# Transformer block: stick-breaking plus latent attention, then gated convolutional feed-forward

A Trainium2 kernel in Tile, and a series of changes to it. Each change is traced through the code, then its result is given.

The kernel splits activations and weights into high and low parts, and `three` sums three TensorE products per block into one of the eight banks of `pp`. `x_chunk` and `gen_v(0)` run interleaved, then four head pairs of stick-breaking attention and eight latent-attention heads fill `mix`, with Python generators placing projection work between score and output steps. `gen_wo_sb` leaves eight partial output sums in `y_sb`; after `pool_stack.close()` the pool `fp` is opened on the bytes of `at` for the rest of the output projection and the feed-forward loop. Tags with a fixed number of slots, together with generated semaphores, order DMA, TensorE, ScalarE, VectorE and GpSimd; a tile's slot is released only after all its accesses.

## The inputs

The reference program's inputs, by name, type and shape:

~~~text
x: float32 [1, 512, 2048]
positions: int32 [1, 512]
g_attn_pre: float32 [1, 2048]
w_in: float32 [1, 2048, 3904]
g_cq: float32 [1, 512]
w_uq: float32 [1, 512, 1536]
g_ckv: float32 [1, 256]
w_ukv: float32 [1, 256, 2048]
g_out_sb: float32 [1, 1024]
g_out_mla: float32 [1, 1024]
w_o: float32 [1, 2048, 2048]
g_attn_post: float32 [1, 2048]
g_ffn_pre: float32 [1, 2048]
w_up: float32 [1, 2048, 11264]
conv_w: float32 [1, 3, 11264]
conv_b: float32 [1, 11264]
w_down: float32 [1, 5632, 2048]
g_ffn_post: float32 [1, 2048]
~~~

## The kernel

This version passes the check below.

~~~python
import math
from contextlib import ExitStack
import concourse.bass as bass
import concourse.tile as tile
from concourse import mybir
from concourse._compat import with_exitstack
from concourse.masks import make_identity
F32 = mybir.dt.float32
R32 = mybir.dt.float32r
BF16 = mybir.dt.bfloat16
I32 = mybir.dt.int32
AF = mybir.ActivationFunctionType
ALU = mybir.AluOpType
AX = mybir.AxisListType
PSUM = bass.MemoryType.PSUM
P = 128
S = 512
NT = S // P
DM = 2048
NK = DM // P
SBW = 1024
QR = 512
KVR = 256
DFF = 5632
NFF = DFF // P
EPS = 1e-6
NEG = -1e30
SB_SCALE = 128 ** -0.5
MLA_SCALE = 192 ** -0.5
FC = 4
G_ATTN, G_CQ, G_CKV, G_SB, G_MLA, G_FFN, C_INVF, C_SGN, NG = 0, 16, 20, 22, 30, 38, 54, 55, 56
NU = 2 * NFF
MAGIC = 1.5 * 2.0 ** 23
TWO_PI = 2.0 * math.pi
def _parts(x):
    a = math.floor(x * 32 + 0.5) / 32
    b = math.floor((x - a) * 2.0 ** 18 + 0.5) / 2.0 ** 18
    return a, b, x - a - b
@with_exitstack
def hymba_block(ctx, tc, x, positions, vecs, taps, w_in, w_uq, w_ukv, w_o, g_attn_post, w_up, w_down,
                g_ffn_post, out):
    nc = tc.nc
    te, ve, sc, po, sy = nc.tensor, nc.vector, nc.scalar, nc.gpsimd, nc.sync
    const = ctx.enter_context(tc.tile_pool(name="const", bufs=1))
    hp = ctx.enter_context(tc.tile_pool(name="hp", bufs=4))
    wp = ctx.enter_context(tc.tile_pool(name="wp", bufs=4))
    sm = ctx.enter_context(tc.tile_pool(name="sm", bufs=8))
    pp = ctx.enter_context(tc.tile_pool(name="pp", bufs=8, space=PSUM))
    def bank():
        return pp.tile([P, 512], F32, tag="ps", name="ps")
    def f(t):
        return t.bitcast(F32)
    ident = const.tile([P, P], F32, name="ident")
    make_identity(nc, ident)
    identb = const.tile([P, P], BF16, name="identb")
    po.tensor_copy(identb, ident)
    ones = const.tile([P, P], F32, name="ones")
    po.memset(ones, 1.0)
    sbmask = const.tile([P, P], BF16, name="sbmask")
    po.memset(sbmask, 0.0)
    po.affine_select(out=sbmask, in_=sbmask, pattern=[[1, P]], compare_op=ALU.is_gt, fill=NEG,
                     base=0, channel_multiplier=-1)
    mlamask = const.tile([P, P], BF16, name="mlamask")
    po.memset(mlamask, 0.0)
    po.memset(mlamask[64:128, 0:64], NEG)
    nhalf = const.tile([P, NT], F32, name="nhalf")
    po.memset(nhalf, -0.5)
    halfpi = const.tile([P, 1], F32, name="halfpi")
    po.memset(halfpi, math.pi / 2)
    gv = const.tile([P, NG], F32, name="gv")
    def gcol(base, i):
        return gv[:, base + i:base + i + 1]
    pool_stack = ExitStack()
    vp = ctx.enter_context(tc.tile_pool(name="vp", bufs=8))
    at = pool_stack.enter_context(tc.tile_pool(name="at", bufs=1))
    def new_raw(shape):
        return wp.tile(shape, F32, tag="wr", name="wr", bufs=2)
    def load_w(src, r0, kn, c0, cols):
        raw = new_raw([P, kn, cols])
        sy.dma_start(raw, src[r0:r0 + kn * P, c0:c0 + cols].rearrange("(k p) c -> p k c", p=P))
        hi = wp.tile([P, kn, cols], R32, tag="wh", name="wh")
        sc.copy(hi, raw)
        lo = wp.tile([P, kn, cols], R32, tag="wl", name="wl")
        ve.tensor_tensor(lo, raw, f(hi), ALU.subtract)
        return hi, lo
    def three(ps, lh, ll, rh, rl, start, stop):
        te.matmul(ps, lh, rh, start=start, stop=False)
        te.matmul(ps, lh, rl, start=False, stop=False)
        te.matmul(ps, ll, rh, start=False, stop=stop)
    def rstd_of(ss, n):
        m = sm.tile([P, NT], F32, tag="ms", name="ms")
        ve.tensor_scalar(m, ss, 1.0 / n, EPS, ALU.mult, ALU.add)
        r = sm.tile([P, NT], F32, tag="rs", name="rs", bufs=8)
        po.tensor_tensor(r, m, nhalf, ALU.pow)
        return r
    def col_sums(acc):
        ps = bank()
        for t in range(NT):
            te.matmul(ps[:, t:t + 1], acc[:, t * P:(t + 1) * P], ones[:, 0:1], start=True, stop=True)
        return ps[:, 0:NT]
    def bcast(rs, page):
        ps = bank()
        for t in range(NT):
            d = sm.tile([P, P], F32, tag="diag", name="diag", bufs=2)
            ve.tensor_scalar_mul(d, ident, rs[:, t:t + 1])
            te.matmul(ps[:, t * P:(t + 1) * P], ones, d, start=True, stop=True)
        ve.tensor_copy(page, ps)
        return page
    def new_h():
        return [(hp.tile([P, 4, S], R32, tag="hh", name="hh"), hp.tile([P, 4, S], R32, tag="hl", name="hl"))
                for _ in range(4)]
    def wblock(src, c0, h, nk=NK, cols=None):
        banks = [bank(), bank()]
        for kg in range(NK // 4):
            wh, wl = load_w(src, kg * 512, 4, c0, 256)
            hh, hl = h[kg]
            for kk in range(4):
                for m in range(2):
                    ms = slice(m * P, (m + 1) * P)
                    three(banks[m], wh[:, kk, ms], wl[:, kk, ms], hh[:, kk, :], hl[:, kk, :],
                          kg == 0 and kk == 0, kg == 3 and kk == 3)
        return banks
    def page(tag, bufs, dt=F32):
        return at.tile([P, S], dt, tag=tag, name=tag, bufs=bufs)
    def pg_t(dt=F32):
        return page("t", 2, dt)
    def pg_qk(dt=F32):
        return page("qk", 12, dt)
    def pg_v(dt=F32):
        return vp.tile([P, S], dt, tag="v", name="v")
    def pg_o(dt=F32):
        return page("o", 8, dt)
    def pg_acc(dt=F32):
        return page("acc", 5, dt)
    def pg_at(dt=F32):
        return page("aT", 5, dt)
    sc.dma_start(gv, vecs)
    ssx = sm.tile([P, 4, NT], F32, tag="ssx", name="ssx", bufs=1)
    h = new_h()
    def x_chunk(c):
        xs = []
        for t in range(NT):
            xt = pg_qk() if c < 2 else pg_o()
            sy.dma_start(xt, x[t * P:(t + 1) * P, c * 512:(c + 1) * 512])
            xs.append(xt)
        for kk in range(4):
            k = 4 * c + kk
            ps = bank()
            for t in range(NT):
                te.transpose(ps[:, t * P:(t + 1) * P], xs[t][:, kk * P:(kk + 1) * P], ident)
            hh, hl = h[c]
            sc.activation(hh[:, kk, :], ps, AF.Copy, scale=gcol(G_ATTN, k))
            ve.scalar_tensor_tensor(hl[:, kk, :], ps, gcol(G_ATTN, k), f(hh[:, kk, :]), ALU.mult, ALU.subtract)
        return xs
    def x_squares(c, xs):
        for t in range(NT):
            junk = pg_qk()
            sc.activation(junk, xs[t], AF.Square, accum_out=ssx[:, c, t:t + 1])
    def run(gen, us=None):
        done = 0.0
        for cost in gen:
            done += cost
            if us is not None and done >= us:
                return
    def chain(*gens):
        for g in gens:
            yield from g
    def split(src, hi, lo):
        sc.copy(hi, src)
        ve.tensor_tensor(lo, src, f(hi), ALU.subtract)
    def scaled(ps, bc):
        t = pg_t()
        ve.tensor_tensor(t, ps, bc, ALU.mult)
        return t
    def parts(src, pgf):
        hi, lo = pgf(R32), pgf(R32)
        split(src, hi, lo)
        return hi, lo
    def wgen(src, c0, banks):
        for kg in range(NK // 4):
            wh, wl = load_w(src, kg * 512, 4, c0, 256)
            hh, hl = h[kg]
            for kk in range(4):
                for m in range(2):
                    ms = slice(m * P, (m + 1) * P)
                    three(banks[m], wh[:, kk, ms], wl[:, kk, ms], hh[:, kk, :], hl[:, kk, :],
                          kg == 0 and kk == 0, kg == 3 and kk == 3)
                yield 1.3
    def transposes(a):
        bA, bB, bC = bank(), bank(), bank()
        for j in (3, 2, 1, 0):
            for b in range(j + 1):
                dst = {3: bA[:, b * P:(b + 1) * P], 2: bB[:, b * P:(b + 1) * P], 1: bC[:, b * P:(b + 1) * P],
                       0: bB[:, 384:512]}[j]
                te.transpose(dst, a(b, j), ident)
        hl = []
        for bk, n in ((bA, 512), (bB, 512), (bC, 256)):
            if n == 256:
                both = pg_at(R32)
                hi, lo = both[:, 0:256], both[:, 256:512]
            else:
                hi, lo = pg_at(R32), pg_at(R32)
            sc.copy(hi, bk[:, :n])
            ve.tensor_tensor(lo, bk[:, :n], f(hi), ALU.subtract)
            hl.append((hi, lo))
        return hl
    def weigh(hl, vget):
        o = bank()
        for j, g, c0, n in ((3, 0, 0, 512), (2, 1, 0, 384), (1, 2, 0, 256), (0, 1, 384, 128)):
            vh, vl = vget(j)
            hi, lo = hl[g]
            three(o[:, 0:n], vh, vl, hi[:, c0:c0 + n], lo[:, c0:c0 + n], j == 3, j == 0)
        return o
    def scores(b, dst, pairs, mask, diag):
        k0 = min(b, 2) * P
        first = True
        for (qh, ql, kh, kl) in pairs:
            qs = slice(b * P, (b + 1) * P)
            three(dst, qh[:, qs], ql[:, qs], kh[:, k0:S], kl[:, k0:S], first, False)
            first = False
        te.matmul(diag, identb, mask, start=False, stop=True)
    def all_scores(pairs, mask):
        z0, z1, z23 = bank(), bank(), bank()
        scores(0, z0, pairs, mask, z0[:, 0:128])
        scores(1, z1[:, 0:384], pairs, mask, z1[:, 0:128])
        scores(2, z23[:, 0:256], pairs, mask, z23[:, 0:128])
        scores(3, z23[:, 256:512], pairs, mask, z23[:, 384:512])
        return ((z0, 0, 512), (z1, 0, 384), (z23, 0, 256), (z23, 384, 512))
    def aget(a0, a1, a23):
        def get(b, j):
            if b == 0:
                return a0[:, j * P:(j + 1) * P]
            if b == 1:
                return a1[:, (j - 1) * P:j * P]
            if b == 2:
                return a23[:, (j - 2) * P:(j - 1) * P]
            return a23[:, 384:512]
        return get
    def add_sq(acc, src):
        if acc is None:
            acc = pg_acc()
            sc.activation(acc, src, AF.Square)
            return acc
        q = page("sq", 1)
        sc.activation(q, src, AF.Square)
        po.tensor_tensor(acc, acc, q, ALU.add)
        return acc
    v_sb = {}
    def gen_v(vb):
        banks = [bank() for _ in range(NT)]
        for kg in range(NK // 2):
            wh, wl = load_w(w_in, kg * 256, 2, 2 * SBW + vb * 512, 512)
            for kk in range(2):
                k = 2 * kg + kk
                hh, hl = h[k // 4]
                for t in range(NT):
                    ts_ = slice(t * P, (t + 1) * P)
                    three(banks[t], hh[:, k % 4, ts_], hl[:, k % 4, ts_], wh[:, kk, :], wl[:, kk, :],
                          k == 0, k == NK - 1)
                yield 2.6
        v_sb[vb] = []
        for t in range(NT):
            hi, lo = pg_v(R32), pg_v(R32)
            sc.activation(hi, banks[t], AF.Copy, scale=rx[:, t:t + 1])
            ve.scalar_tensor_tensor(lo, banks[t], rx[:, t:t + 1], f(hi), ALU.mult, ALU.subtract)
            v_sb[vb].append((hi, lo))
    qk_sb = {}
    def gen_qk(pr):
        banks = [bank(), bank()]
        yield from wgen(w_in, pr * 256, banks)
        q = [parts(b, pg_qk) for b in banks]
        banks = [bank(), bank()]
        yield from wgen(w_in, SBW + pr * 256, banks)
        k = [parts(scaled(b, rx_bc), pg_qk) for b in banks]
        for i in range(2):
            qk_sb[2 * pr + i] = (q[i], k[i])
    o_sb = {}
    acc_sb = None
    def sb_scores(hd):
        q, k = qk_sb.pop(hd)
        regs = all_scores([(*q, *k)], sbmask)
        om = [page("om", 3) for _ in range(3)]
        s = [page("s", 3) for _ in range(3)]
        for b, (z, c0, c1) in enumerate(regs):
            i = min(b, 2)
            sc.activation(om[i][:, c0:c1], z[:, c0:c1], AF.Sigmoid, scale=nsx[:, b:b + 1])
            sc.activation(s[i][:, c0:c1], z[:, c0:c1], AF.Sigmoid, scale=sx[:, b:b + 1])
            ve.tensor_tensor_scan(om[i][:, c0:c1], om[i][:, c0:c1], ones[:, 0:1].broadcast_to([P, c1 - c0]),
                                  1.0, ALU.mult, ALU.mult)
            ve.tensor_tensor(s[i][:, c0 + 1:c1], s[i][:, c0 + 1:c1], om[i][:, c0:c1 - 1], ALU.mult)
        return aget(*s)
    def sb_out(hd, hl):
        nonlocal acc_sb
        hs = slice((hd % 4) * P, (hd % 4 + 1) * P)
        v = v_sb[hd // 4]
        o = weigh(hl, lambda j: (v[j][0][:, hs], v[j][1][:, hs]))
        o_sb[hd] = pg_o()
        ve.tensor_copy(o_sb[hd], o)
        acc_sb = add_sq(acc_sb, o_sb[hd])
    def sb_pair(pr, fill):
        a = sb_scores(2 * pr)
        run(fill, 9.0)
        hl = transposes(a)
        a = sb_scores(2 * pr + 1)
        run(fill, 5.0)
        sb_out(2 * pr, hl)
        run(fill, 5.0)
        hl = transposes(a)
        run(fill, 6.0)
        sb_out(2 * pr + 1, hl)
        run(fill)
    def rope_tables():
        posi = at.tile([P, S], I32, tag="aT", name="posi", bufs=5)
        sc.dma_start(posi, positions.partition_broadcast(P))
        def tmp():
            return pg_at()
        ang, a1, a2 = tmp(), tmp(), tmp()
        ve.tensor_copy(ang, posi)
        ve.tensor_scalar_mul(ang, ang, gcol(C_INVF, 0))
        m12, m22 = MAGIC * 2.0 ** 12, MAGIC * 2.0 ** 22
        ve.tensor_scalar_add(a1, ang, m12)
        ve.tensor_scalar_add(a1, a1, -m12)
        ve.tensor_tensor(ang, ang, a1, ALU.subtract)
        ve.tensor_scalar_add(a2, a1, m22)
        ve.tensor_scalar_add(a2, a2, -m22)
        ve.tensor_tensor(a1, a1, a2, ALU.subtract)
        p1, p2, p3 = _parts(TWO_PI)
        kk = tmp()
        def turns(src, fac):
            ve.tensor_scalar(kk, src, fac, MAGIC, ALU.mult, ALU.add)
            ve.tensor_scalar_add(kk, kk, -MAGIC)
        def reduce(r, terms):
            for s_, c_ in terms:
                ve.scalar_tensor_tensor(r, s_, c_, r, ALU.mult, ALU.add)
        turns(ang, 1.0 / TWO_PI)
        reduce(ang, ((kk, -p1), (kk, -p2), (kk, -p3)))
        tt = tmp()
        for src, unit in ((a1, 2.0 ** 12), (a2, 2.0 ** 22)):
            c = math.remainder(unit, TWO_PI)
            ca, cb, cc = (v / unit for v in _parts(c))
            turns(src, c / unit / TWO_PI)
            ve.tensor_scalar_mul(tt, src, ca)
            reduce(tt, ((kk, -p1), (src, cb), (kk, -p2), (src, cc), (kk, -p3)))
            ve.tensor_tensor(ang, ang, tt, ALU.add)
        turns(ang, 1.0 / TWO_PI)
        reduce(ang, ((kk, -p1), (kk, -p2), (kk, -p3)))
        ve.tensor_scalar(ang, ang, 3.1415925, -3.1415925, ALU.min, ALU.max)
        cos, ssin = page("cos", 1), page("ssin", 1)
        sc.activation(ssin, ang, AF.Sin, scale=gcol(C_SGN, 0))
        ve.scalar_tensor_tensor(tt, ang, -1.0, ang, ALU.mult, ALU.max)
        sc.activation(cos, tt, AF.Sin, bias=halfpi, scale=-1.0)
        return cos, ssin
    lat = {}
    def gen_latent(name, c0, n, gbase, pgf):
        res, acc = [], None
        for blk in range(n // 2):
            banks = [bank(), bank()]
            yield from wgen(w_in, c0 + blk * 256, banks)
            for m, ps in enumerate(banks):
                i = 2 * blk + m
                t = scaled(ps, rx_bc)
                acc = add_sq(acc, t)
                hi, lo = pgf(R32), pgf(R32)
                sc.activation(hi, t, AF.Copy, scale=gcol(gbase, i))
                ve.scalar_tensor_tensor(lo, t, gcol(gbase, i), f(hi), ALU.mult, ALU.subtract)
                res.append((hi, lo))
        lat[name] = res, acc
    def rotate(ps, cs, sn, pgf):
        t, u = pg_t(), pg_t()
        ve.tensor_tensor(t, ps, cs, ALU.mult)
        for qd in range(4):
            src = slice(32 * (qd ^ 1), 32 * (qd ^ 1) + 32)
            ve.tensor_tensor(u[32 * qd:32 * qd + 32, :], ps[src, :], sn[src, :], ALU.mult)
        ve.tensor_tensor(t, t, u, ALU.add)
        return parts(t, pgf)
    def gen_kr():
        c2, s2 = page("om", 3), page("om", 3)
        ve.tensor_tensor(c2, cos, rx_bc, ALU.mult)
        ve.tensor_tensor(s2, ssin, rx_bc, ALU.mult)
        ps = bank()
        for kg in range(2):
            raw = new_raw([P, 8, 64])
            sy.dma_start(raw, w_in[kg * 1024:(kg + 1) * 1024, 3840:3904].rearrange("(k p) c -> p k c", p=P))
            wh = wp.tile([P, 8, 2, 64], R32, tag="wh", name="wh")
            wl = wp.tile([P, 8, 2, 64], R32, tag="wl", name="wl")
            for i in range(2):
                sc.copy(wh[:, :, i, :], raw)
                ve.tensor_tensor(wl[:, :, i, :], raw, f(wh[:, :, i, :]), ALU.subtract)
            for kk in range(8):
                k_ = kg * 8 + kk
                hh, hl = h[k_ // 4]
                three(ps, wh[:, kk], wl[:, kk], hh[:, k_ % 4, :], hl[:, k_ % 4, :], k_ == 0, k_ == NK - 1)
                yield 0.65
        lat["kr"] = rotate(ps, c2, s2, lambda dt: page("kr", 2, dt))
    vgen = gen_v(0)
    for c in range(4):
        xs = x_chunk(c)
        run(vgen, 4 * 2.6 - 0.1)
        x_squares(c, xs)
    ssr = sm.tile([P, NT], F32, tag="ssr", name="ssr", bufs=2)
    ve.tensor_reduce(ssr, ssx.rearrange("p c t -> p t c"), AX.X, ALU.add)
    rx = rstd_of(ssr, DM)
    sx = sm.tile([P, NT], F32, tag="sx", name="sx", bufs=1)
    nsx = sm.tile([P, NT], F32, tag="nsx", name="nsx", bufs=1)
    ve.tensor_scalar_mul(sx, rx, SB_SCALE)
    ve.tensor_scalar_mul(nsx, rx, -SB_SCALE)
    run(vgen)
    rx_bc = bcast(rx, page("rx", 1))
    cos, ssin = rope_tables()
    run(gen_qk(0))
    sb_pair(0, gen_qk(1))
    sb_pair(1, chain(gen_qk(2), gen_v(1)))
    sb_pair(2, gen_qk(3))
    sb_pair(3, chain(gen_latent("cq", 3 * SBW, 4, G_CQ, pg_v), gen_kr()))
    (cq, acc_cq), (krh, krl) = lat["cq"], lat["kr"]
    lkv = gen_latent("ckv", 3 * SBW + QR, 2, G_CKV, lambda dt: page("ckv", 4, dt))
    run(lkv, 6.0)
    rsb = rstd_of(col_sums(acc_sb), SBW)
    rq = rstd_of(col_sums(acc_cq), QR)
    sq_ = sm.tile([P, NT], F32, tag="sx", name="sq_", bufs=1)
    nsq = sm.tile([P, NT], F32, tag="nsx", name="nsq", bufs=1)
    ve.tensor_scalar_mul(sq_, rq, MLA_SCALE)
    ve.tensor_scalar_mul(nsq, rq, -MLA_SCALE)
    run(lkv)
    ckv, acc_ckv = lat["ckv"]
    wm, v_mla, rope_q, qk_mla = {}, {}, {}, {}
    def gen_pair(pr):
        wm[pr] = [load_w(w_ukv, 0, 2, pr * 512, 512)] + [load_w(w_uq, g * 256, 2, pr * 384, 384) for g in range(2)]
        ps = bank()
        for kk in range(4):
            wh, wl = wm[pr][1 + kk // 2]
            three(ps, wh[:, kk % 2, 256:384], wl[:, kk % 2, 256:384], cq[kk][0], cq[kk][1], kk == 0, kk == 3)
            yield 0.65
        rope_q[pr] = rotate(ps, cos, ssin, pg_acc)
    q_mla = {}
    def gen_q(hd):
        pr, e = hd // 2, hd % 2
        cs_ = slice(e * 128, e * 128 + 128)
        ps = bank()
        for kk in range(4):
            wh, wl = wm[pr][1 + kk // 2]
            three(ps, wh[:, kk % 2, cs_], wl[:, kk % 2, cs_], cq[kk][0], cq[kk][1], kk == 0, kk == 3)
            yield 0.65
        q_mla[hd] = parts(ps, pg_qk)
    def gen_k(hd):
        pr, e = hd // 2, hd % 2
        wkh, wkl = wm[pr][0]
        cs_ = slice(e * 256, e * 256 + 128)
        ps = bank()
        for kk in range(2):
            three(ps, wkh[:, kk, cs_], wkl[:, kk, cs_], ckv[kk][0], ckv[kk][1], kk == 0, kk == 1)
            yield 0.65
        qk_mla[hd] = q_mla.pop(hd), parts(scaled(ps, rkv_bc), pg_qk)
    def gen_vm(pr):
        wkh, wkl = wm[pr][0]
        v_mla[pr] = []
        for tp in range(2):
            ps = bank()
            hi, lo = pg_o(R32), pg_o(R32)
            for ti in range(2):
                t = 2 * tp + ti
                ts_ = slice(t * P, (t + 1) * P)
                cs_ = slice(ti * 256, (ti + 1) * 256)
                for kk in range(2):
                    rh = wkh[:, kk, :].rearrange("p (h x) -> p h x", h=2)[:, :, 128:256]
                    rl = wkl[:, kk, :].rearrange("p (h x) -> p h x", h=2)[:, :, 128:256]
                    three(ps[:, cs_], ckv[kk][0][:, ts_], ckv[kk][1][:, ts_], rh, rl, kk == 0, kk == 1)
                    yield 0.33
                sc.activation(hi[:, cs_], ps[:, cs_], AF.Copy, scale=rkv[:, t:t + 1])
                ve.scalar_tensor_tensor(lo[:, cs_], ps[:, cs_], rkv[:, t:t + 1], f(hi[:, cs_]),
                                        ALU.mult, ALU.subtract)
            v_mla[pr].append((hi, lo))
    def mla_scores(hd):
        e = hd % 2
        (qh, ql), (kh, kl) = qk_mla.pop(hd)
        hs = slice(64 * e, 64 * e + 64)
        rh, rl = rope_q[hd // 2]
        regs = all_scores([(qh, ql, kh, kl), (rh[hs], rl[hs], krh[hs], krl[hs])], mlamask)
        mx = sm.tile([P, NT], F32, tag="mx", name="mx", bufs=2)
        for b, (z, c0, c1) in enumerate(regs):
            ve.tensor_reduce(mx[:, b:b + 1], z[:, c0:c1], AX.X, ALU.max)
        nb = sm.tile([P, NT], F32, tag="nb", name="nb", bufs=2)
        ve.tensor_tensor(nb, mx, nsq, ALU.mult)
        den = sm.tile([P, NT], F32, tag="den", name="den", bufs=2)
        p = [page(("om", "s")[e], 3) for _ in range(3)]
        for b, (z, c0, c1) in enumerate(regs):
            sc.activation(p[min(b, 2)][:, c0:c1], z[:, c0:c1], AF.Exp, bias=nb[:, b:b + 1], scale=sq_[:, b:b + 1],
                          accum_out=den[:, b:b + 1])
        rden = sm.tile([P, NT], F32, tag="rden", name="rden", bufs=2)
        ve.reciprocal(rden, den)
        for b, (z, c0, c1) in enumerate(regs):
            pt = p[min(b, 2)][:, c0:c1]
            po.tensor_scalar(pt, pt, rden[:, b:b + 1], 1.0, ALU.mult, ALU.mult)
        return aget(*p)
    acc_mla = None
    def mla_out(hd, hl):
        nonlocal acc_mla
        vv, e = v_mla[hd // 2], hd % 2
        def vs(j):
            c = slice((j % 2) * 256 + e * P, (j % 2) * 256 + (e + 1) * P)
            return vv[j // 2][0][:, c], vv[j // 2][1][:, c]
        o = weigh(hl, vs)
        mh, ml = mix[2 + hd // 4]
        g_ = gcol(G_MLA, hd)
        sc.activation(mh[:, hd % 4, :], o, AF.Copy, scale=g_)
        ve.scalar_tensor_tensor(ml[:, hd % 4, :], o, g_, f(mh[:, hd % 4, :]), ALU.mult, ALU.subtract)
        acc_mla = add_sq(acc_mla, o)
    def gen_next(hd):
        if hd % 2 == 0 and hd < 8:
            yield from gen_pair(hd // 2)
        if hd < 8:
            yield from gen_q(hd)
            yield from gen_k(hd)
    mix = new_h()
    first = chain(gen_pair(0), gen_q(0), gen_q(1))
    run(first, 6 * 0.65 - 0.1)
    rkv = rstd_of(col_sums(acc_ckv), KVR)
    run(first, 4 * 0.65 - 0.1)
    rkv_bc = bcast(rkv, page("rx", 1))
    run(first)
    run(gen_k(0))
    run(gen_vm(0))
    run(gen_k(1))
    a = {0: mla_scores(0)}
    for i in range(8):
        hh, hl = mix[i // 4]
        sc.activation(hh[:, i % 4, :], o_sb[i], AF.Copy, scale=gcol(G_SB, i))
        ve.scalar_tensor_tensor(hl[:, i % 4, :], o_sb[i], gcol(G_SB, i), f(hh[:, i % 4, :]),
                                ALU.mult, ALU.subtract)
    y_sb = {}
    def gen_wo_sb(c):
        ws = [load_w(w_o, kg * 256, 2, c * 512, 512) for kg in range(4)]
        for tp in range(2):
            banks = [bank(), bank()]
            for k_ in range(8):
                mh, ml = mix[k_ // 4]
                wh, wl = ws[k_ // 2]
                for i in range(2):
                    ts_ = slice((2 * tp + i) * P, (2 * tp + i + 1) * P)
                    three(banks[i], mh[:, k_ % 4, ts_], ml[:, k_ % 4, ts_], wh[:, k_ % 2, :], wl[:, k_ % 2, :],
                          k_ == 0, k_ == 7)
                yield 1.3
            for i in range(2):
                t = 2 * tp + i
                y_sb[t, c] = pg_v()
                sc.activation(y_sb[t, c], banks[i], AF.Copy, scale=rsb[:, t:t + 1])
    early = chain(gen_wo_sb(0), gen_wo_sb(1))
    for hd in range(8):
        nxt = gen_next(hd + 2) if hd < 6 else early
        hl = transposes(a.pop(hd))
        if hd + 1 < 8:
            a[hd + 1] = mla_scores(hd + 1)
        run(nxt, 4.0 if hd < 7 else 8.0)
        mla_out(hd, hl)
        run(nxt, None if hd < 6 else 4.0)
        if hd % 2 == 0 and hd < 6:
            run(gen_vm(hd // 2 + 1))
    run(early, 6.0)
    rmla = rstd_of(col_sums(acc_mla), 1024)
    run(early)
    pool_stack.close()
    fp = ctx.enter_context(tc.tile_pool(name="fp", bufs=1))
    def fpage(tag, bufs, dt=F32):
        return fp.tile([P, S], dt, tag=tag, name=tag, bufs=bufs)
    gvc = fp.tile([P, 4 * NU], F32, name="gvc")
    sy.dma_start(gvc, taps)
    y = {(t, c): fpage("y", 8) if c > 1 else y_sb[t, c] for c in range(4) for t in range(NT)}
    x2 = {(t, c): fpage("x2", 16) for c in range(4) for t in range(NT)}
    gb = [fpage("gb", 4) for _ in range(4)]
    for c in range(4):
        sy.dma_start(gb[c], g_attn_post[:, c * 512:(c + 1) * 512].partition_broadcast(P))
    ssy = sm.tile([P, NT, 8], F32, tag="ssy", name="ssy", bufs=2)
    ve.memset(ssy, 0.0)
    def square_sum(t, c, src, slot):
        junk = fpage("A", 3)
        sc.activation(junk[:, :src.shape[-1]], src, AF.Square, accum_out=ssy[:, t, slot:slot + 1])
    for c in range(3):
        for half in range(0 if c == 2 else 1, 2):
            banks = [bank() for _ in range(NT)]
            for kg in range(4):
                wh, wl = load_w(w_o, (half * 8 + kg * 2) * P, 2, c * 512, 512)
                for kk in range(2):
                    k_ = half * 8 + kg * 2 + kk
                    mh, ml = mix[k_ // 4]
                    for t in range(NT):
                        ts_ = slice(t * P, (t + 1) * P)
                        three(banks[t], mh[:, k_ % 4, ts_], ml[:, k_ % 4, ts_], wh[:, kk, :], wl[:, kk, :],
                              kg == 0 and kk == 0, kg == 3 and kk == 1)
            for t in range(NT):
                if half == 0:
                    sc.activation(y[t, c], banks[t], AF.Copy, scale=rsb[:, t:t + 1])
                else:
                    ve.scalar_tensor_tensor(y[t, c], banks[t], rmla[:, t:t + 1], y[t, c],
                                            ALU.mult, ALU.add)
                    square_sum(t, c, y[t, c], c)
                    po.tensor_tensor(y[t, c], y[t, c], gb[c], ALU.mult)
                    sy.dma_start(x2[t, c], x[t * P:(t + 1) * P, c * 512:(c + 1) * 512])
    for t in range(NT):
        sy.dma_start(x2[t, 3], x[t * P:(t + 1) * P, 1536:2048])
    for sub in range(2):
        cs_ = slice(sub * 256, (sub + 1) * 256)
        ws = [load_w(w_o, kg * 512, 4, 1536 + sub * 256, 256) for kg in range(4)]
        for t in range(NT):
            bk = bank()
            ts_ = slice(t * P, (t + 1) * P)
            for half in range(2):
                for ki in range(8):
                    k_ = half * 8 + ki
                    mh, ml = mix[k_ // 4]
                    wh, wl = ws[k_ // 4]
                    three(bk[:, half * 256:(half + 1) * 256], mh[:, k_ % 4, ts_], ml[:, k_ % 4, ts_],
                          wh[:, k_ % 4, :], wl[:, k_ % 4, :], ki == 0, ki == 7)
            yv = y[t, 3][:, cs_]
            sc.activation(yv, bk[:, 0:256], AF.Copy, scale=rsb[:, t:t + 1])
            ve.scalar_tensor_tensor(yv, bk[:, 256:512], rmla[:, t:t + 1], yv, ALU.mult, ALU.add)
            square_sum(t, 3, yv, 3 + sub)
            ve.tensor_tensor(yv, yv, gb[3][:, cs_], ALU.mult)
    h2 = new_h()
    ssx2 = sm.tile([P, NT, 4], F32, tag="ssx2", name="ssx2", bufs=1)
    for t in range(NT):
        s1 = sm.tile([P, 1], F32, tag="s1", name="s1", bufs=4)
        ve.tensor_reduce(s1, ssy[:, t, 0:5], AX.X, ALU.add)
        ve.tensor_scalar(s1, s1, 1.0 / DM, EPS, ALU.mult, ALU.add)
        r1 = sm.tile([P, 1], F32, tag="r1", name="r1", bufs=4)
        po.tensor_tensor(r1, s1, nhalf[:, 0:1], ALU.pow)
        for c in range(4):
            ve.scalar_tensor_tensor(x2[t, c], y[t, c], r1, x2[t, c], ALU.mult, ALU.add)
            ps = bank()
            for kk in range(4):
                te.transpose(ps[:, kk * P:(kk + 1) * P], x2[t, c][:, kk * P:(kk + 1) * P], ident)
            hh, hl = h2[c]
            ts_ = slice(t * P, (t + 1) * P)
            for kk in range(4):
                g_ = gcol(G_FFN, 4 * c + kk)
                sc.activation(hh[:, kk, ts_], ps[:, kk * P:(kk + 1) * P], AF.Copy, scale=g_)
                ve.scalar_tensor_tensor(hl[:, kk, ts_], ps[:, kk * P:(kk + 1) * P], g_, f(hh[:, kk, ts_]),
                                        ALU.mult, ALU.subtract)
        for c in range(4):
            junk = fpage("A", 3)
            sc.activation(junk, x2[t, c], AF.Square, accum_out=ssx2[:, t, c:c + 1])
    ssr = sm.tile([P, NT], F32, tag="ssr", name="ssr", bufs=2)
    ve.tensor_reduce(ssr, ssx2, AX.X, ALU.add)
    r2 = rstd_of(ssr, DM)
    r2_bc = bcast(r2, fpage("r2", 1))
    def conv(ps, ci):
        a = fpage("A", 3)
        ve.tensor_tensor(a, ps, r2_bc, ALU.mult)
        b = fpage("B", 4)
        w0, w1, w2, bb = (gvc[:, i * NU + ci:i * NU + ci + 1] for i in range(4))
        sc.activation(b, a, AF.Identity, bias=bb, scale=w2)
        ve.scalar_tensor_tensor(b[:, 0:S - 1], a[:, 1:S], w1, b[:, 0:S - 1], ALU.mult, ALU.add)
        ve.scalar_tensor_tensor(b[:, 0:S - 2], a[:, 2:S], w0, b[:, 0:S - 2], ALU.mult, ALU.add)
        return b
    def wblock_halves(src, c0, hx):
        banks = [bank(), bank()]
        ws = [load_w(src, kg * 512, 4, c0, 256) for kg in range(4)]
        for half in range(2):
            hs = slice(half * 256, (half + 1) * 256)
            for kg in range(4):
                wh, wl = ws[kg]
                hh, hl = hx[kg]
                for kk in range(4):
                    for m in range(2):
                        ms = slice(m * P, (m + 1) * P)
                        three(banks[m][:, hs], wh[:, kk, ms], wl[:, kk, ms], hh[:, kk, hs], hl[:, kk, hs],
                              kg == 0 and kk == 0, kg == 3 and kk == 3)
        return banks
    ssy = sm.tile([P, NT, 8], F32, tag="ssy", name="ssy", bufs=2)
    ve.memset(ssy, 0.0)
    nch = NFF // FC
    for ch in range(nch):
        gh = []
        for hf in range(FC // 2):
            ci = ch * FC + hf * 2
            if ch == 0 and hf == 0:
                bg = wblock_halves(w_up, ci * P, h2)
            else:
                bg = wblock(w_up, ci * P, h2)
            gates = []
            for m in range(2):
                b = conv(bg[m], ci + m)
                sc.activation(b, b, AF.Gelu_apprx_tanh)
                gates.append(b)
            bv = wblock(w_up, DFF + ci * P, h2)
            for m in range(2):
                b = conv(bv[m], NFF + ci + m)
                ve.tensor_tensor(b, gates[m], b, ALU.mult)
                hi, lo = fpage("g", 8, R32), fpage("g", 8, R32)
                split(b, hi, lo)
                gh.append((hi, lo))
        last = ch == nch - 1
        if last:
            gb = [fpage("gb", 4) for _ in range(4)]
            for c in range(4):
                sy.dma_start(gb[c], g_ffn_post[:, c * 512:(c + 1) * 512].partition_broadcast(P))
        for c in range(4):
            ws = [load_w(w_down, (ch * FC + g * 2) * P, 2, c * 512, 512) for g in range(FC // 2)]
            banks = [bank() for _ in range(NT)]
            def prod(k_, t):
                ts_ = slice(t * P, (t + 1) * P)
                wh, wl = ws[k_ // 2]
                three(banks[t], gh[k_][0][:, ts_], gh[k_][1][:, ts_], wh[:, k_ % 2, :], wl[:, k_ % 2, :],
                      k_ == 0, k_ == FC - 1)
            if last and c == 3:
                for t in range(NT):
                    for k_ in range(FC):
                        prod(k_, t)
            else:
                for k_ in range(FC):
                    for t in range(NT):
                        prod(k_, t)
            for t in range(NT):
                if ch == 0:
                    sc.copy(y[t, c], banks[t])
                else:
                    ve.tensor_tensor(y[t, c], banks[t], y[t, c], ALU.add)
                if last:
                    square_sum(t, c, y[t, c], c)
                    (ve if c == 3 else po).tensor_tensor(y[t, c], y[t, c], gb[c], ALU.mult)
    for t in range(NT):
        s1 = sm.tile([P, 1], F32, tag="s1", name="s1", bufs=4)
        ve.tensor_reduce(s1, ssy[:, t, 0:4], AX.X, ALU.add)
        ve.tensor_scalar(s1, s1, 1.0 / DM, EPS, ALU.mult, ALU.add)
        r1 = sm.tile([P, 1], F32, tag="r1", name="r1", bufs=4)
        po.tensor_tensor(r1, s1, nhalf[:, 0:1], ALU.pow)
        for c in range(4):
            ve.scalar_tensor_tensor(x2[t, c], y[t, c], r1, x2[t, c], ALU.mult, ALU.add)
            sy.dma_start(out[t * P:(t + 1) * P, c * 512:(c + 1) * 512], x2[t, c])
def _layout(inputs):
    import numpy as np
    a = {n: np.asarray(v) for n, v in inputs.items()}
    def cols(name):
        return a[name][0].reshape(-1, P).T
    inv_freq = (10000.0 ** (-np.arange(32) / 32)).astype(np.float32)
    invf = np.tile(inv_freq, 4)[:, None]
    sgn = np.tile(np.repeat(np.array([1.0, -1.0], np.float32), 32), 2)[:, None]
    taps = [a["conv_w"][0, i].reshape(-1, P).T for i in range(3)]
    vecs = np.concatenate([cols("g_attn_pre"), cols("g_cq"), cols("g_ckv"), cols("g_out_sb"), cols("g_out_mla"),
                           cols("g_ffn_pre"), invf, sgn], axis=1)
    uq = a["w_uq"][0].reshape(QR, 4, 2, 192)
    uq = np.concatenate([uq[..., :128].reshape(QR, 4, 256), uq[..., 128:].reshape(QR, 4, 128)], axis=2)
    return {
        "x": a["x"][0, ::-1],
        "positions": a["positions"][0, ::-1],
        "vecs": vecs,
        "taps": np.concatenate(taps + [cols("conv_b")], axis=1),
        "w_in": a["w_in"][0],
        "w_uq": uq.reshape(QR, 1536),
        "w_ukv": a["w_ukv"][0],
        "w_o": a["w_o"][0],
        "g_attn_post": a["g_attn_post"],
        "w_up": a["w_up"][0],
        "w_down": a["w_down"][0],
        "g_ffn_post": a["g_ffn_post"],
    }
def kernel(**inputs):
    import numpy as np
    import concourse.bacc as bacc
    from concourse.bass_utils import run_bass_kernel_spmd
    nc = bacc.Bacc("TRN2", target_bir_lowering=False, num_devices=1, dynamic_dma_scratch_size=1024)
    arrays, args = {}, []
    for name, arr in _layout(inputs).items():
        arr = np.ascontiguousarray(arr)
        arrays[f"in_{name}_dram"] = arr
        args.append(nc.dram_tensor(f"in_{name}_dram", arr.shape, mybir.dt.from_np(arr.dtype),
                                   kind="ExternalInput").ap())
    args.append(nc.dram_tensor("out_0_dram", (S, DM), F32, kind="ExternalOutput").ap())
    with tile.TileContext(nc) as tc:
        hymba_block(tc, *args)
    r = run_bass_kernel_spmd(nc, [arrays], core_ids=[0])
    res = r.results[0]["out_0_dram"]
    return np.ascontiguousarray(res[::-1])[None]
~~~

## The check

Each version is built for the chip and then run in the instruction-level simulator with its race detector on. The run must end, and the outputs must be finite and agree with the reference within bounds. A version can fail by a data race (a PSUM bank conflict among them), a semaphore race, a deadlock, NaN or inf, wrong values, a read of memory that it has not written, or a refusal by the build. The simulator fills memory that was never written with NaN and refuses most reads of bytes that still belong to an earlier tile. Tile gives a tile its slot at its first write; tiles of one tag take their slots in the order in which the code first writes them, while other ready work may be reordered; a deadlock over slots is found when the kernel is built.

## Change 1, to the kernel above

~~~diff
--- before.py
+++ after.py
@@ -71,8 +71,8 @@
     def gcol(base, i):
         return gv[:, base + i:base + i + 1]
     pool_stack = ExitStack()
-    vp = ctx.enter_context(tc.tile_pool(name="vp", bufs=8))
     at = pool_stack.enter_context(tc.tile_pool(name="at", bufs=1))
+    vp = pool_stack.enter_context(tc.tile_pool(name="vp", bufs=8))
     def new_raw(shape):
         return wp.tile(shape, F32, tag="wr", name="wr", bufs=2)
     def load_w(src, r0, kn, c0, cols):
~~~

The change opens `vp` on `pool_stack` after `at`, instead of on `ctx` before it, so both pools end at `pool_stack.close()`. Two things are to be checked: whether the `y_sb` tiles that `y` names for `c` 0 and 1 keep their contents through every use after `pool_stack.close()`, and whether every tile of `fp` can get its bytes without waiting on a `vp` tile still needed later.

`gen_wo_sb` makes the eight `y_sb` tiles with `y_sb[t, c] = pg_v()` for `c` 0 and 1. Tag `v` has 8 slots and serves, in code order, 8 tiles of `v_sb[0]`, 8 of `v_sb[1]`, 8 of `cq` and then these 8. No later line calls `pg_v`, so no tile of the tag follows them. A tile's release depends on all its accesses, including those traced after `pool_stack.close()`, down to the last sum of `y[t, c]` into `x2[t, c]`. The contents stay.

`at` has 48 pages of 2,048 bytes, 98,304 bytes, and `vp`, opened after it, lies above. `fp` is the only pool opened after the close and starts where `at` started. It needs `gvc`, 1,408 bytes, and 8 + 16 + 4 + 3 + 1 + 4 + 8 = 44 pages for `y`, `x2`, `gb`, `A`, `r2`, `B` and `g`: 91,520 bytes. That ends 6,784 bytes below `vp`.

No line after the close names a tile of `at`, so its range clears through work that needs no `fp` tile. No `fp` tile waits on `y_sb`.

Verdict: it passes the check.

Result: the version passed the check.

## Change 2, to the kernel above

~~~diff
--- before.py
+++ after.py
@@ -127,7 +127,7 @@
     def pg_qk(dt=F32):
         return page("qk", 12, dt)
     def pg_v(dt=F32):
-        return vp.tile([P, S], dt, tag="v", name="v")
+        return page("v", 8, dt)
     def pg_o(dt=F32):
         return page("o", 8, dt)
     def pg_acc(dt=F32):
@@ -590,7 +590,7 @@
                 if half == 0:
                     sc.activation(y[t, c], banks[t], AF.Copy, scale=rsb[:, t:t + 1])
                 else:
-                    ve.scalar_tensor_tensor(y[t, c], banks[t], rmla[:, t:t + 1], y[t, c],
+                    ve.scalar_tensor_tensor(y[t, c], banks[t], rmla[:, t:t + 1], y_sb.get((t, c), y[t, c]),
                                             ALU.mult, ALU.add)
                     square_sum(t, c, y[t, c], c)
                     po.tensor_tensor(y[t, c], y[t, c], gb[c], ALU.mult)
~~~

The change makes `pg_v` take its pages from tag `v` of `at` instead of from `vp`, and reads the earlier partial sum through `y_sb.get`. Two things are to be checked: whether the `y_sb` pages that `y` still names share no bytes with `fp` tiles needed before their last use, and whether `y_sb.get((t, c), y[t, c])` yields the `half == 0` sum for each `c`.

`at` now has 48 + 8 = 56 pages, and `y_sb` fills the 8 of tag `v`. `pool_stack.close()` ends `at`, and `fp` is opened on its range, but `y` still names those pages for `c` 0 and 1. The range is not clear until their last access. One access is `square_sum(t, c, y[t, c], c)`, which writes `junk = fpage("A", 3)`, an `fp` tile; another multiplies by `gb[c]`, also in `fp`. So `fp` waits for `y_sb`, and `y_sb` waits for `fp`.

The sums of `c` 0 and 1 go into `y_sb` in place and free their banks. For `c` 2, `sc.activation(y[t, c], banks[t], AF.Copy, scale=rsb[:, t:t + 1])` must write an `fp` page, so four banks stay held; `half == 1` reads that page and holds four more. With 8 of 8 taken, `bk = bank()` waits. The four `ws` of `sub` 0 hold all four `wh` slots; the loads of `sub` 1 then hold both `wr` slots, and the third waits.

The lookup itself is right: it yields `y_sb` for `c` 0 and 1 and the `half == 0` page for `c` 2.

Verdict: it deadlocks.

Result: the version deadlocked.

~~~text
DeadlockException: Deadlock detected!
Tile ps_5382 (needed by I-5383, InstMatmult from kernel.py::87) is waiting for a slot of tag 'ps' (without tag= or offset=, a tile's tag is its name) of pool 'pp' (bufs=8); all of that tag's slots are held by ps_5082, ps_5083, ps_5084, ps_5085, ps_5210, ps_5211, ps_5212, ps_5213.
Tile wh_5600 (needed by I-5601, InstTensorCopy from kernel.py::82) is waiting for a slot of tag 'wh' (without tag= or offset=, a tile's tag is its name) of pool 'wp' (bufs=4); all of that tag's slots are held by wh_5360, wh_5366, wh_5372, wh_5378.
Tile wr_5610 (needed by I-5611, InstDMACopy from kernel.py::80) is waiting for a slot of tag 'wr' (without tag= or offset=, a tile's tag is its name) of pool 'wp' (bufs=2); all of that tag's slots are held by wr_5598, wr_5604.
[cut]
~~~

## Change 3, to the kernel above

This one passes the check and is taken as given; a later change starts from it.

~~~diff
--- before.py
+++ after.py
@@ -590,7 +590,7 @@
                 if half == 0:
                     sc.activation(y[t, c], banks[t], AF.Copy, scale=rsb[:, t:t + 1])
                 else:
-                    ve.scalar_tensor_tensor(y[t, c], banks[t], rmla[:, t:t + 1], y[t, c],
+                    ve.scalar_tensor_tensor(y[t, c], banks[t], rmla[:, t:t + 1], y_sb.get((t, c), y[t, c]),
                                             ALU.mult, ALU.add)
                     square_sum(t, c, y[t, c], c)
                     po.tensor_tensor(y[t, c], y[t, c], gb[c], ALU.mult)
~~~

## Change 4, on top of change 1

~~~diff
--- before.py
+++ after.py
@@ -564,7 +564,7 @@
         return fp.tile([P, S], dt, tag=tag, name=tag, bufs=bufs)
     gvc = fp.tile([P, 4 * NU], F32, name="gvc")
     sy.dma_start(gvc, taps)
-    y = {(t, c): fpage("y", 8) if c > 1 else y_sb[t, c] for c in range(4) for t in range(NT)}
+    y = {(t, c): fpage("y", 16) for c in range(4) for t in range(NT)}
     x2 = {(t, c): fpage("x2", 16) for c in range(4) for t in range(NT)}
     gb = [fpage("gb", 4) for _ in range(4)]
     for c in range(4):
@@ -590,7 +590,7 @@
                 if half == 0:
                     sc.activation(y[t, c], banks[t], AF.Copy, scale=rsb[:, t:t + 1])
                 else:
-                    ve.scalar_tensor_tensor(y[t, c], banks[t], rmla[:, t:t + 1], y[t, c],
+                    ve.scalar_tensor_tensor(y[t, c], banks[t], rmla[:, t:t + 1], y_sb.get((t, c), y[t, c]),
                                             ALU.mult, ALU.add)
                     square_sum(t, c, y[t, c], c)
                     po.tensor_tensor(y[t, c], y[t, c], gb[c], ALU.mult)
~~~

The change gives all sixteen `y` tiles pages in `fp`, and makes the `half == 1` accumulation read `y_sb` where it has an entry. Two things are to be checked: whether the larger `fp` fits, with any tile over `vp` bytes able to wait for the last `y_sb` reads, and whether each `y[t, c]` for `c` 0 and 1 is written in full before it is read.

With sixteen `y` pages `fp` has 52 pages and `gvc`: 106,496 + 1,408 = 107,904 bytes. In the version it starts from, `at` has 98,304 bytes with the 16,384 of `vp` above it, both closed. `fp` fits in their 114,688 but reaches 9,600 bytes into `vp`, over five of the eight slots, and `y_sb` fills all eight. The range of `fp` is clear only after those tiles' last reads. That read is the `half == 1` `ve.scalar_tensor_tensor` through `y_sb.get`, and it writes `y[t, c]`, now an `fp` page. The write waits for the range and the range waits for the read, which is the same instruction.

So `c` 0 keeps its four banks, `c` 1 keeps four more, and `c` 2 with `half == 0` finds 8 of 8 held. Its four loads fill the four `wh` slots; the next half's first two loads hold both `wr` slots, and a third waits.

The second place holds: for `c` 0 and 1 that instruction names all 512 columns of `y[t, c]`, ahead of `square_sum`. It can never start, so the build stops.

Verdict: it deadlocks.

Result: the version deadlocked.

~~~text
DeadlockException: Deadlock detected!
Tile ps_5091 (needed by I-5101, InstMatmult from kernel.py::87) is waiting for a slot of tag 'ps' (without tag= or offset=, a tile's tag is its name) of pool 'pp' (bufs=8); all of that tag's slots are held by ps_4803, ps_4804, ps_4805, ps_4806, ps_4947, ps_4948, ps_4949, ps_4950.
Tile wh_5225 (needed by I-5226, InstTensorCopy from kernel.py::82) is waiting for a slot of tag 'wh' (without tag= or offset=, a tile's tag is its name) of pool 'wp' (bufs=4); all of that tag's slots are held by wh_5097, wh_5127, wh_5157, wh_5187.
Tile wr_5283 (needed by I-5284, InstDMACopy from kernel.py::80) is waiting for a slot of tag 'wr' (without tag= or offset=, a tile's tag is its name) of pool 'wp' (bufs=2); all of that tag's slots are held by wr_5223, wr_5253.
[cut]
~~~

## Change 5, to the kernel above

~~~diff
--- before.py
+++ after.py
@@ -154,7 +154,7 @@
         return xs
     def x_squares(c, xs):
         for t in range(NT):
-            junk = pg_qk()
+            junk = pg_v()
             sc.activation(junk, xs[t], AF.Square, accum_out=ssx[:, c, t:t + 1])
     def run(gen, us=None):
         done = 0.0
~~~

The change makes `x_squares` take its `junk` page from `pg_v` instead of `pg_qk`. Two things are to be checked: whether the eight slots of tag `v` can serve the sixteen `junk` tiles and then the `hi` and `lo` tiles of `gen_v(0)` in the order of first writes, and whether tag `qk` still gives `x_chunk` and `gen_qk` their pages without a circular wait.

The loop calls `x_squares(c, xs)` four times with four tiles each, so tag `v` gets 16 `junk` tiles. The four calls of `run(vgen, 4 * 2.6 - 0.1)` each stop at a fourth yield, which uses up the 16 yields of `gen_v(0)`. Its `hi, lo = pg_v(R32), pg_v(R32)` lines run only in the later `run(vgen)`, after `rx`. The order of first writes is therefore 16 `junk`, then 8 `v_sb` tiles. No line reads `junk`; each one's only access is its own `sc.activation`, which needs `xs[t]` and no `v_sb` tile. A slot is released when that write ends, so 8 slots serve the 16 and then the 8.

Tag `qk` loses 16 tiles. It serves 4 + 4 pages of `x_chunk(0)` and `x_chunk(1)`, then 4 + 4 of `gen_qk(0)`. With 12 slots the first four of `gen_qk(0)` find free ones. The other four reuse `x` pages whose last accesses, the transposes and squares, stand earlier and need no `gen_qk` tile. Four banks remain for the transposes beside the four of `gen_v(0)`. No wait turns back on itself.

Verdict: it passes the check.

Result: the version passed the check.

## Change 6, on top of change 3

~~~diff
--- before.py
+++ after.py
@@ -127,7 +127,7 @@
     def pg_qk(dt=F32):
         return page("qk", 12, dt)
     def pg_v(dt=F32):
-        return vp.tile([P, S], dt, tag="v", name="v")
+        return page("v", 8, dt)
     def pg_o(dt=F32):
         return page("o", 8, dt)
     def pg_acc(dt=F32):
@@ -140,7 +140,7 @@
     def x_chunk(c):
         xs = []
         for t in range(NT):
-            xt = pg_qk() if c < 2 else pg_o()
+            xt = pg_v() if c < 2 else pg_qk()
             sy.dma_start(xt, x[t * P:(t + 1) * P, c * 512:(c + 1) * 512])
             xs.append(xt)
         for kk in range(4):
@@ -564,7 +564,7 @@
         return fp.tile([P, S], dt, tag=tag, name=tag, bufs=bufs)
     gvc = fp.tile([P, 4 * NU], F32, name="gvc")
     sy.dma_start(gvc, taps)
-    y = {(t, c): fpage("y", 8) if c > 1 else y_sb[t, c] for c in range(4) for t in range(NT)}
+    y = {(t, c): fpage("y", 16) for c in range(4) for t in range(NT)}
     x2 = {(t, c): fpage("x2", 16) for c in range(4) for t in range(NT)}
     gb = [fpage("gb", 4) for _ in range(4)]
     for c in range(4):
~~~

The change moves `pg_v` pages into `at`, loads `x` chunks into `pg_v` and `pg_qk` pages, and puts all `y` tiles in `fp`. Two things are to be checked: whether each `fp` tile, `y` and `gvc` included, can get its bytes without waiting on a `y_sb` read that itself waits for it, and whether tags `v` and `qk` can serve `x_chunk`, `x_squares` and `gen_v(0)`.

`at` now has 48 + 8 = 56 pages, 114,688 bytes, and `y_sb` sits in its eight `v` pages. `fp` has 52 pages and `gvc`, 107,904 bytes, and is opened on the range of the closed `at`. That range is clear only when the `y_sb` pages have had their last read. For `c` 0 and 1 this is the `half == 1` `ve.scalar_tensor_tensor`, where `y_sb.get((t, c), y[t, c])` is the addend and `y[t, c]`, an `fp` page, the output. The output waits for the range, the range waits for the read of the addend, and one instruction does both. The load of `gvc` waits with it.

The four banks of `c` 0 and the four of `c` 1 stay unread, so `c` 2 with `half == 0` has none of the 8. Its four loads hold all four `wh` slots; two loads of the next half hold both `wr` slots, and the third waits.

The other place holds. Tag `v` serves 8 `x` pages and later 8 `v_sb` tiles. Tag `qk` holds at most 8 `x` pages, leaving four slots for `junk`, which nothing reads.

Verdict: it deadlocks.

Result: the version deadlocked.

~~~text
DeadlockException: Deadlock detected!
Tile ps_5090 (needed by I-5100, InstMatmult from kernel.py::87) is waiting for a slot of tag 'ps' (without tag= or offset=, a tile's tag is its name) of pool 'pp' (bufs=8); all of that tag's slots are held by ps_4802, ps_4803, ps_4804, ps_4805, ps_4946, ps_4947, ps_4948, ps_4949.
Tile wh_5224 (needed by I-5225, InstTensorCopy from kernel.py::82) is waiting for a slot of tag 'wh' (without tag= or offset=, a tile's tag is its name) of pool 'wp' (bufs=4); all of that tag's slots are held by wh_5096, wh_5126, wh_5156, wh_5186.
Tile wr_5282 (needed by I-5283, InstDMACopy from kernel.py::80) is waiting for a slot of tag 'wr' (without tag= or offset=, a tile's tag is its name) of pool 'wp' (bufs=2); all of that tag's slots are held by wr_5222, wr_5252.
[cut]
~~~
